# A change to a kernel

A Trainium2 kernel in raw Bass. Each change is traced through the code before it is run; then its result is given, and at the end why.

## The inputs

From the reference program:

~~~python
D_MODEL = 1024
BATCH = 1
SEQ = 256
DEPTH = 2
N_MIXERS = 2
RET_QK_DIM = 256
RET_HEADS = D_MODEL // RET_QK_DIM
RET_V_DIM = 2 * RET_QK_DIM
RET_QK = RET_HEADS * RET_QK_DIM
RET_V = RET_HEADS * RET_V_DIM
RET_CHUNK = 128
ROPE_BASE = 10000.0
DILATED_PAIRS = ((128, 1), (512, 4), (2048, 16))
ATT_GROUPS = 3
ATT_HEAD_DIM = 64
ATT_HEADS = D_MODEL // ATT_HEAD_DIM
ATT_GROUP_W = ATT_HEADS * ATT_HEAD_DIM
BAND_BLOCK = 128
NUM_BUCKETS = 32
MAX_DISTANCE = 2048
D_FF = ((8 * D_MODEL + 3 * 256 - 1) // (3 * 256)) * 256
DEEPNORM_ALPHA = (2 * DEPTH) ** 0.25
DEEPNORM_BETA = (8 * DEPTH) ** -0.25
LN_EPS = 1e-5
GN_EPS = 1e-5
GRID_W = 64
CTX_LEN = 256
N_EVEN = (DEPTH + 1) // 2
N_ODD = DEPTH // 2
C_HYENA = D_MODEL // 2
C_NA = D_MODEL - C_HYENA
NA_HEAD_DIM = 32
NA_HEADS = C_NA // NA_HEAD_DIM
NA_WIN_R = 8
NA_WIN_C = 16
NA_QB = 16
NA_BAND = NA_QB + NA_WIN_C
HYENA_ORDER = 2
HYENA_SHORT = 3
HYENA_EMB = 33
HYENA_BANDS = (HYENA_EMB - 1) // 2
HYENA_FILTER_HID = 64
def setup_inputs(seed=0):
    out = dict(first_inputs(seed))
    for name, value in second_inputs(seed + 1).items():
        if name != "x":
            out[name + "_2"] = value
    return out
def setup_inputs(seed=0):
    import zlib
    import numpy as np
    out = dict(_drawn_inputs(seed))
    spreads = {}
    factors = {'rel_bias': 2.976,
     'hy_f_b1_2': 2.698,
     'hy_f_b2_2': 2.713,
     'hy_f_freq_2': 8.0,
     'na_rpb_2': 2.863,
     'b_router_2': 2.837,
     'final_g_2': 8.535,
     'hy_short_b_2': 2.808}
    for name, (base, spread) in spreads.items():
        noise = np.random.default_rng([zlib.crc32(name.encode()), seed]).standard_normal(out[name].shape)
        drawn = base * np.exp(spread * noise) if base else spread * noise
        out[name] = __import__('jax').numpy.asarray(drawn.astype(out[name].dtype))
    for name, factor in factors.items():
        out[name] = (out[name] * factor).astype(out[name].dtype)
    return out
~~~

## The kernel

This version passes the check below. Parts that the changes do not touch are left out, as marked.

~~~python
from contextlib import ExitStack
import numpy as np
import concourse.bass as bass
from concourse import mybir
F32 = mybir.dt.float32
ALU = mybir.AluOpType
ACT = mybir.ActivationFunctionType
AX_X = mybir.AxisListType.X
P = 128
T = 256
TT = T // P
D = 1024
KD = D // P
# ... lines 14 to 20 left out
BANK = 512
NEG = -1.0e30
RH, RDK, RDV = 4, 256, 512
AG, AH, AHD = 3, 16, 64
# ... lines 25 to 28 left out
NH, NHD = 16, 32
# ... lines 30 to 32 left out
EXPERTS, FEXP = 8, 3584
# ... lines 34 to 75 left out
class Signal:
    def __init__(self, sem, stages, credits=0):
        self.sem = sem
        self.base = {}
        total = credits
        for name, count in stages:
            self.base[name] = total
            total += count
# ... lines 84 to 90 stand in the diff
TOKEN_BANK = (7, 7, 5, 7)
FORWARD_BANK = (5, 6, 5, 6)
BACK_BANK = (5, 6, 5, 5)
# ... lines 94 to 97 left out
def att_blocks(h):
    if h >= 12:
        return ()
    first = 9 * (h // 4 + 1) + (0, 3, 5, 7)[h % 4]
    return tuple(range(first, first + (3, 2, 2, 2)[h % 4]))
def build(nc, a, out):
    ctx = ExitStack()
    with ctx:
# ... lines 106 to 109 left out
        FR = mybir.dt.float32r
# ... lines 111 to 113 left out
        x_hi = sb("x_hi", [P, KD, T], FR)
        x_lo = sb("x_lo", [P, KD, T], FR)
        h_hi = sb("h_hi", [P, KD, T], FR)
        h_lo = sb("h_lo", [P, KD, T], FR)
        x_tok = sb("x_tok", [P, TT, D])
        work = sb("work", [P, TT, D])
# ... lines 120 to 128 left out
        mod = sb("mod", [P, 4, 24, 2])
        mod_a = sb("mod_a", [P, KD, 2])
        stat = sb("stat", [P, 64])
        router_w = sb("router_w", [P, KD, EXPERTS])
        router_b = sb("router_b", [P, EXPERTS])
        router_cols = sb("router_cols", [P, KD, 2 * EXPERTS], FR)
# ... lines 135 to 147 left out
        ps = ctx.enter_context(nc.psum_tensor("ps", [P, 8, BANK], F32))
        ident, rev, ones, tri, iota = (sq[:, i, :] for i in range(5))
# ... lines 150 to 159 left out
        def col(name, i, n=1):
            return cols[:, COL_AT[name] + i:COL_AT[name] + i + n]
# ... lines 162 to 171 left out
        def ada_acc(hl, j, ctx=0):
# ... lines 173 to 229 left out
        mod_tmp = hid[:, 0:2048].rearrange("p (k t) -> p k t", k=KD)
# ... lines 231 to 248 left out
        m_tok_hi = over_big("m_tok_hi", 4096, TT, D)
        m_tok_lo = over_big("m_tok_lo", 6144, TT, D)
# ... lines 251 to 253 left out
        gates_dram = nc.dram_tensor("gate_rows", [1, 4 * D], F32, kind="Internal").ap()
# ... lines 255 to 258 left out
        ada_step = sem("ada_step")
        ada_turned = sem("ada_turned")
        hi_ready = sem("hi_ready")
        split_ready = sem("split_ready")
        split_free = sem("split_free")
# ... lines 264 to 269 left out
        ln_in = sem("ln_in")
# ... lines 271 to 273 left out
        CUT = [("x0", 4), ("ret0", 4), ("ret1", 4), ("x1", 4), ("x2", 4), ("att", 4), ("x3", 4), ("m0", 4),
               ("mc", 4), ("hy", 4), ("nat", 2), ("m1", 4), ("m3", 4)]
        transposed = Signal(sem("transposed"), TR)
        fm_hi = Signal(sem("fm_hi"), CUT)
        fm_saved = Signal(sem("fm_saved"), CUT)
        x_kept = sem("x_kept")
        modulated = Signal(sem("modulated"), [("x1", 1), ("x3", 1), ("m0", 4), ("mc", 4), ("m1", 2), ("m2", 4), ("m3", 2)])
        act_modulated, mod_ready = sem("act_modulated"), sem("mod_ready")
# ... lines 282 to 287 left out
        x_summed = Signal(sem("x_summed"), [(n, 2) for n in ("mix", "ffn2", "fourier", "moe")])
        tile_summed = Signal(sem("tile_summed"), [(n, 1) for n in
                             ("ret_out", "ffn0", "att_out", "ffn1", "mix_out", "ffn2", "fourier")])
        acc_read = Signal(sem("acc_read"), [(n, 4) for n in
# ... lines 292 to 318 left out
        ada_saved = sem("ada_saved")
# ... lines 320 to 341 left out
        router_cut = sem("router_cut")
# ... lines 343 to 345 left out
        routed, route_exp = sem("routed"), sem("route_exp")
        route_var = sem("route_var")
        dve_step, act_step = sem("dve_step"), sem("act_step")
        def used(stage, n):
            return SPLIT + 2 * (FIRST_BLOCK[stage] + n) + 2
        block = ctx.enter_context(nc.Block())
        @block.sync
        def _(sp):
# ... lines 354 to 452 left out
            sp.dma_start(out[0:P, :], work[:, 0, :]).then_inc(out_done, 16)
            for half in range(2):
                c = slice(half * BANK, half * BANK + BANK)
                sp.wait_ge(x_ready.sem, x_ready.after("fin", 1 + half))
                sp.dma_start(out[P:2 * P, c], work[:, 1, c]).then_inc(out_done, 16)
            sp.wait_ge(out_done, 48)
        @block.gpsimd
        def _(pool):
# ... lines 461 to 470 left out
            def load_modulation(hl, first=0, end=12):
                for b in range(first, end):
                    n = 12 * hl + b
                    if n >= ADA_SLOTS:
                        pool.wait_ge(ada_used, n - ADA_SLOTS + 1)
                    c0 = (hl % 2) * 3 * D + b // 4 * D
                    k0 = 2 * (b % 4)
                    pool.dma_start(ada_raw[:, n % ADA_SLOTS, :, :], ada[:, hl // 2, k0:k0 + 2, c0:c0 + D]
                                   ).then_inc(ada_in[n % ADA_SLOTS], 16)
            def save_gate(hl):
# ... lines 481 to 487 stand in the diff
            def load_gate(hl, used_by):
                pool.wait_ge(*used_by)
                pool.dma_start(ln_gb[:, 0, :], gates_dram[0, hl * D:(hl + 1) * D].partition_broadcast(P)
                               ).then_inc(ln_in, 16)
                bias = a["b_ada_2"][hl // 2, (hl % 2) * 3072 + 2048:(hl % 2) * 3072 + 3072]
                pool.dma_start(ln_gb[:, 1, :], bias.partition_broadcast(P)).then_inc(ln_in, 16)
            def load_ln(n):
                if n == 2:
                    pool.wait_ge(x_ready.sem, x_ready.after("x2", 1))
                elif n:
                    pool.wait_ge(x_kept, 2 if n == 1 else 4)
                pool.dma_start(ln_gb[:, 0, :], a["ln_gain"][n // 2, n % 2, :].partition_broadcast(P)
                               ).then_inc(ln_in, 16)
                pool.dma_start(ln_gb[:, 1, :], a["ln_bias"][n // 2, n % 2, :].partition_broadcast(P)
                               ).then_inc(ln_in, 16)
# ... lines 503 to 520 left out
            pool.wait_ge(fm_saved.sem, fm_saved.after("att", 3))
# ... lines 522 to 534 left out
            pool.wait_ge(fm_saved.sem, fm_saved.after("mc", 3))
# ... lines 536 to 544 left out
            load_gate(0, (fm_saved.sem, fm_saved.after("nat", 1)))
            pool.dma_start(f_cs, a["fourier"][:, 0:4, :]).then_inc(aux["fourier_in"], 16)
            pool.dma_start(f_sin, a["fourier"][:, 4, :]).then_inc(aux["fourier_in"], 16)
            load_modulation(2, 0, ADA_SLOTS)
            load_gate(1, (x_summed.sem, x_summed.after("mix", 1)))
# ... lines 550 to 552 left out
            load_gate(2, (x_summed.sem, x_summed.after("ffn2", 1)))
            save_gate(3)
            load_gate(3, (x_summed.sem, x_summed.after("fourier", 1)))
            pool.dma_start(final_g, a["final_g_2"].partition_broadcast(P)).then_inc(aux["final_g"], 16)
        @block.tensor
        def _(pe):
            mm = nc.tensor.matmul
# ... lines 560 to 571 left out
            def x_all(k):
                return x_hi[:, k, :], x_lo[:, k, :]
# ... lines 574 to 588 left out
            def zero_products(n):
                for _ in range(n):
                    mm(ps[:, 7, :], m_zero[:, 0:P], m_zero, start=True, stop=True)
# ... lines 592 to 594 left out
            def tile_turned(stage, src, t):
                pe.wait_ge(x_ready.sem, x_ready.after(stage, t))
                for b in range(2):
                    for c in range(4):
                        last = nc.tensor.transpose(ps[:, 2 * t + b, c * P:(c + 1) * P],
                                                   src[:, t, (4 * b + c) * P:(4 * b + c + 1) * P], ident)
                    last.then_inc(transposed.sem, 1)
            def project_wide(stage, n, g, tiles, shift=0, after_quarter=None, banks=None, after_half=None, after_third=None):
# ... lines 603 to 608 left out
                for q in range(4):
                    hi, lo = (v.rearrange("p (k w) -> p k w", k=2) for v in half_block(stage, n + q // 2, q % 2))
                    for t, tile in enumerate(tiles):
                        for k in range(2):
                            kk = 2 * q + k
                            bank = 2 + (base + g + t + shift) % 6 if banks is None else banks[t]
# ... lines 615 to 645 left out
            def glu(stage, units, odd, tiles, lhs, at=HERE, per_item=0, after_first=None, in_second=None,
# ... lines 647 to 679 left out
                def turn(u, at, width=4):
# ... lines 681 to 754 left out
            def modulation(hl, stage, parts=range(24), unit=5, steps=None, bank=None):
                bank = 4 + hl % 2 if bank is None else bank
                pe.wait_ge(silu_done.sem, silu_done.after(stage, unit))
                pe.wait_ge(ada_step, steps or (40, 64, 88, 112)[hl])
                for f in parts:
                    c = slice(f % 8 * P, (f % 8 + 1) * P)
                    last = mm(ps[:, bank, 2 * f:2 * f + 1], ada_acc(hl, f // 8)[:, c], ones[:, 0:1],
                              start=True, stop=True)
                    if hl == 0 and f < 16:
                        last = mm(ps[:, bank, 2 * f + 1:2 * f + 2], ada_acc(hl, f // 8, 1)[:, c], ones[:, 0:1],
                                  start=True, stop=True)
                last.then_inc(ada_turned, 1)
# ... lines 767 to 790 left out
            def ret_values(h):
                pe.wait_ge(st_saved, h + 1)
                pe.wait_ge(proj_saved.sem, proj_saved.after("ret_in", 8 + 2 * h + 1))
                for t in range(TT):
# ... lines 795 to 797 left out
                    bank = 1 + u % 3
# ... lines 799 to 846 left out
            def att_block(n):
                part, bank = n % 9 // 3, 6 + n % 2
# ... lines 849 to 883 left out
            def att_mix(h, it):
# ... lines 885 to 889 left out
                both = psf[:, at:at + 2 * AHD].rearrange("p (a c) -> p a c", a=2)
# ... lines 891 to 1010 left out
            def modulated_input(stage):
                transposes(stage, work, KD, ready=stage)
# ... lines 1013 to 1124 left out
            def nat_mix(h, it):
# ... lines 1126 to 1129 left out
                both = psf[:, at:at + 2 * NHD].rearrange("p (a c) -> p a c", a=2)
# ... lines 1131 to 1166 left out
            pe.wait_ge(fm_saved.sem, fm_saved.after("hy", 3))
            wait_acc("mix_out")
            accumulate("mix_out", 0, x_tile, 0, True, False)
            pe.wait_ge(nat_scaled, TT)
            transposes("nat", work, 4, first_bank=6)
            accumulate("mix_out", 1, x_tile, 2, False, False)
            pe.wait_ge(fm_saved.sem, fm_saved.after("nat", 0))
            accumulate("mix_out", 2, x_tile, 4, False, False)
            pe.wait_ge(fm_saved.sem, fm_saved.after("nat", 1))
            accumulate_last("mix_out", 3, x_tile, 6)
            glu("ffn2", 5, True, TT, x_tile, src="m1", rows=work)
# ... lines 1178 to 1180 left out
            pe.wait_ge(ada_saved, 4)
            pe.wait_ge(gate_kept, 1)
            pe.wait_ge(aux["fourier_in"], 32)
            for g in range(4):
                pe.wait_ge(modulated.sem, modulated.after("m2", g))
# ... lines 1186 to 1193 left out
            for d in range(KD):
# ... lines 1195 to 1197 left out
                for part in range(2):
                    for t in range(TT):
# ... lines 1200 to 1202 left out
                        last = mm(ps[:, 4 + q, (d % 2) * T:(d % 2 + 1) * T], waves, turns,
# ... lines 1204 to 1206 left out
            wait_acc("fourier")
            for b in range(3):
                pe.wait_ge(proj_saved.sem, proj_saved.after("four_y", b))
# ... lines 1210 to 1229 stand in the diff
                        pe.wait_ge(m_tok_saved, q + 1)
                    for c in range(4):
                        k = 4 * (q % 2) + c
# ... lines 1233 to 1245 stand in the diff
            mm(ps[:, 4, 8:16], ones, m0, start=True, stop=False)
# ... lines 1247 to 1253 stand in the diff
                    for t in range(TT):
                        last = mm(psf[:, bank * BANK + k * P:bank * BANK + (k + 1) * P], src[:, t, k * P:(k + 1) * P], m_sel[:, t, :],
                                  start=t == 0, stop=t == TT - 1)
                last.then_inc(gathered, 1)
            def scatter(nth, stop=False):
                pe.wait_ge(yc_ready, nth + 1)
                for t in range(TT):
                    for half in range(2):
                        bank = (2, 3, 5, 7)[2 * t + half]
                        c = slice(half * 512, half * 512 + 512)
                        rows = m_selt[:, t * P:(t + 1) * P]
                        mm(ps[:, bank, :], rows, m_yc_hi[:, c], start=False, stop=False)
                        last = mm(ps[:, bank, :], rows, m_yc_lo[:, c], start=False, stop=stop)
# ... lines 1267 to 1306 left out
        def _(act):
            steps = [0]
            def link(ins):
                steps[0] += 1
                ins.then_inc(act_step, 1)
                act.wait_ge(act_step, steps[0])
            def ahead(stage, n, at=HERE, halves=(0, 1)):
                b = FIRST_BLOCK[stage] + n + AHEAD
                act.wait_ge(landed[SLOT_OF[b]],
                            at.plus(LANDING[b], 32 if b < FIRST_BLOCK["moe"] else 16, 112))
                for h in halves:
                    m = 2 * (b) + h
                    act.wait_ge(split_free, at.plus(m + 1, 12, 84))
                    nc.scalar.activation(w_hi[:, m % SPLIT, :], raw(SLOT_OF[b])[:, h * HALF:(h + 1) * HALF], ACT.Copy
                                         ).then_inc(hi_ready, 1)
            def save_fm(stage, n, first_bank=0, k0=0, hi=x_hi, rows=as_rows):
                for q in range(n):
                    act.wait_ge(transposed.sem, transposed.after(stage, q))
                    nc.scalar.activation(rows(hi[:, k0 + 2 * q:k0 + 2 * q + 2, :]),
                                         ps[:, first_bank + q % 4, :].rearrange("p (a i) -> p a i", i=P), ACT.Copy
                                         ).then_inc(fm_hi.sem, 1)
            def save_modulated(stage, hi=x_hi):
                for q in range(4):
                    act.wait_ge(modulated.sem, modulated.after(stage, q))
                    nc.scalar.activation(hi[:, 2 * q:2 * q + 2, :], mod_tmp[:, 2 * q:2 * q + 2, :], ACT.Copy
                                         ).then_inc(fm_hi.sem, 1)
            turns = [0]
            def tile_modulated(stage, t, b):
                q = 2 * t + b
                act.wait_ge(transposed.sem, transposed.after(stage, q))
                for i in range(4):
                    c = 4 * b + i
                    if stage in NORM_OF:
                        bias, scale = col("ln_b", 8 * NORM_OF[stage] + c), col("ln_g", 8 * NORM_OF[stage] + c)
                    else:
                        bias, scale = mod[:, int(stage[1]), c, 0:1], mod_a[:, c, 1:2]
                    ins = nc.scalar.activation(mod_tmp[:, c, t * P:(t + 1) * P], ps[:, q, i * P:(i + 1) * P],
                                               ACT.Identity, bias=bias, scale=scale)
                ins.then_inc(act_modulated, 1)
                turns[0] += 1
                return turns[0]
            def tile_modulated_high(stage, t, b, turn=None):
                if turn:
                    act.wait_ge(act_modulated, turn)
                else:
                    act.wait_ge(modulated.sem, modulated.after(stage, 0 if stage in NORM_OF else t))
                c = slice(4 * b, 4 * b + 4)
                nc.scalar.activation(x_hi[:, c, t * P:(t + 1) * P], mod_tmp[:, c, t * P:(t + 1) * P], ACT.Copy
                                     ).then_inc(fm_hi.sem, 1)
            def root(stage, tiles=range(TT)):
                for t in tiles:
                    act.wait_ge(moments.sem, moments.after(stage, t))
                    nc.scalar.activation(stat[:, 20 + t:21 + t], stat[:, 16 + t:17 + t], ACT.Sqrt
                                         ).then_inc(roots.sem, 1)
# ... lines 1361 to 1388 stand in the diff
                    ready(t)
                    square(src, t, work[:, t, :])
                root(stage)
            def glu(stage, units, odd, tiles, at=HERE, per_item=0, after_turn=None, in_second=None,
# ... lines 1393 to 1397 left out
                def high(u, at, width=4):
                    act.wait_ge(h_turned.sem, at.plus(h_turned.after(stage, u), 1, per_item))
                    src = psf[:, 6 * BANK:6 * BANK + width * tiles * P].rearrange("p (f t) -> p f t", f=width)
                    nc.scalar.activation(h_hi[:, 0:width, 0:tiles * P], src, ACT.Copy).then_inc(h_high.sem, 1)
                def silu(u, n, at, width=512):
                    act.wait_ge(split_free, at.plus(used(stage, n), 12, 84))
# ... lines 1404 to 1457 left out
            for nb in range(8):
# ... lines 1459 to 1465 left out
                for t in range(TT):
                    dst = (r_v if nb < 4 else r_gate)[:, t, (nb % 4) * BANK:(nb % 4 + 1) * BANK]
# ... lines 1468 to 1475 left out
            tile_modulated_high("x1", 0, 0, tile_modulated("x1", 0, 0))
            root("ln0", (1,))
            tile_modulated_high("x1", 0, 1, tile_modulated("x1", 0, 1))
            tile_modulated_high("x1", 1, 0)
            ahead("ret_out", 7)
            tile_modulated_high("x1", 1, 1, tile_modulated("x1", 1, 1))
# ... lines 1482 to 1486 left out
            def att_high(n):
# ... lines 1488 to 1494 left out
                if part == 0:
                    ins = nc.scalar.activation(turned(a_q_hi, quad, g), src.rearrange("p (a i) -> p a i", i=P), ACT.Copy,
                                               scale=AHD ** -0.5)
# ... lines 1498 to 1552 left out
            tile_modulated_high("x3", 0, 0, tile_modulated("x3", 0, 0))
            root("ln2", (1,))
            tile_modulated_high("x3", 0, 1, tile_modulated("x3", 0, 1))
            tile_modulated_high("x3", 1, 0)
            ahead("att_out", 3)
            tile_modulated_high("x3", 1, 1, tile_modulated("x3", 1, 1))
# ... lines 1559 to 1587 left out
            def x_of(stage, n):
                def ready(t):
                    act.wait_ge(x_summed.sem, x_summed.after(stage, t))
                return ready
# ... lines 1592 to 1626 left out
            def z_middle(i):
                ahead("w_in", 6 + i)
                act.wait_ge(split_free, used("w_in", 6 + i))
                for f in range(2):
                    c = 2 * i + f
                    ins = nc.scalar.activation(z[:, c, :], ps[:, Z_BANK[i], f * T:(f + 1) * T], ACT.Identity,
                                               bias=col("short_b", c), scale=col("short_w", 3 * c + 1))
# ... lines 1634 to 1662 left out
            act.wait_ge(split_free, used("w_in", 5))
            for t in range(4):
                nc.scalar.activation(n_v[:, 0, t, :], in_bank(6 + t), ACT.Copy).then_inc(in_hi, 1)
# ... lines 1666 to 1682 left out
            for t in range(TT):
                act.wait_ge(x_summed.sem, x_summed.after("mix", t))
                square(x_tok, t, work[:, t, :])
                root("m1", (t,))
            act.wait_ge(mod_ready, ACT_STAGE["m1"] + 1)
            tile_modulated_high("m1", 0, 0)
            tile_modulated_high("m1", 0, 1, tile_modulated("m1", 0, 1))
            tile_modulated_high("m1", 1, 0)
            ahead("mix_out", 3)
            tile_modulated_high("m1", 1, 1, tile_modulated("m1", 1, 1))
            glu("ffn2", 5, True, TT)
            rms("m2", x_tok, x_of("ffn2", 0))
            act.wait_ge(ada_turned, 5)
            nc.scalar.activation(mod[:, 2, 16:24, 0], ps[:, 5, 32:48].rearrange("p (f c) -> p f c", c=2)[:, :, 0], ACT.Copy
                                 ).then_inc(gate_kept, 1)
            ahead("ffn2", 32)
            for q in range(8):
                act.wait_ge(banked.sem, banked.after("four_a", q))
                src = ps[:, 4 + q % 4, 0:2 * HALF_WAVES].rearrange("p (a n) -> p a n", a=2)
                dst = f_a[:, q % 2, q // 2, :].rearrange("p (d a n) -> p d a n", d=2, a=2)
                nc.scalar.activation(dst[:, 0, :, :], src[:, :, 0:P], ACT.Copy)
                nc.scalar.activation(dst[:, 1, :, ::-1], src[:, :, 1:HALF_WAVES], ACT.Copy).then_inc(proj_saved.sem, 1)
            for q in range(4):
                act.wait_ge(banked.sem, banked.after("four_y", q))
                nc.scalar.activation(x_hi[:, 2 * q:2 * q + 2, :], ps[:, 4 + q, :], ACT.Copy
# ... lines 1708 to 1728 stand in the diff
                                     ).then_inc(m_g_saved, 1)
            def item_high(nth):
                act.wait_ge(m_g_saved, 2 * nth - 1)
                nc.scalar.activation(x_hi[:, :, 0:P], m_g[:, 0, :, :], ACT.Copy).then_inc(m_x_high, 1)
            act.wait_ge(gathered, 1)
            nc.scalar.activation(x_hi[:, :, 0:P], psf[:, 0:2 * BANK].rearrange("p (k s) -> p k s", k=KD), ACT.Copy
                                 ).then_inc(m_g_saved, 1)
            act.wait_ge(gathered, 2)
            act.wait_ge(m_g_saved, 1)
# ... lines 1738 to 1743 stand in the diff
                at = At(None, e)
                def next_high():
                    act.wait_ge(split_free, at.plus(used("moe", 37), 0, 84))
# ... lines 1747 to 1750 left out
                nc.scalar.activation(stat[:, 27:28], ones[:, 0:1], ACT.Silu)
                def weighted_high():
                    act.wait_ge(split_free, at.plus(used("moe", 41), 0, 84))
                    act.wait_ge(scattered, e + 1)
                    act.wait_ge(sel_kept, e + 2)
                    nc.scalar.activation(m_yc_hi[:, :], ps[:, 0:2, :].rearrange("p b n -> p (b n)"), ACT.Copy,
                                         scale=m_gate).then_inc(yc_high, 1)
# ... lines 1758 to 1760 left out
            for t in range(TT):
                act.wait_ge(x_summed.sem, x_summed.after("moe", t))
                square(x_tok, t, work[:, t, :])
                act.wait_ge(moments.sem, moments.after("fin", t))
                nc.scalar.activation(stat[:, 20 + t:21 + t], stat[:, 16 + t:17 + t], ACT.Sqrt).then_inc(roots.sem, 1)
        @block.vector
        def _(dve):
            V = nc.vector
            steps = [0]
            def link(ins):
                steps[0] += 1
                ins.then_inc(dve_step, 1)
                dve.wait_ge(dve_step, steps[0])
            V.memset(stat[:, 5:6], 0.0).then_inc(split_free, SPLIT)
# ... lines 1775 to 1777 left out
            V.memset(stat[:, 4:5], 0.0).then_inc(acc_read.sem, 4)
            def ahead(stage, n, at=HERE, halves=(0, 1)):
                b = FIRST_BLOCK[stage] + n + AHEAD
                for h in halves:
                    m = 2 * (b) + h
                    dve.wait_ge(hi_ready, at.plus(m + 1, 12, 84))
                    V.tensor_tensor(w_lo[:, m % SPLIT, :], raw(SLOT_OF[b])[:, h * HALF:(h + 1) * HALF],
                                    w_hi[:, m % SPLIT, :].bitcast(F32), ALU.subtract).then_inc(split_ready, 1)
            def save_fm(stage, n, first_bank=0, k0=0, rows=as_rows, hi=x_hi, lo=x_lo):
                for q in range(n):
                    dve.wait_ge(fm_hi.sem, fm_hi.after(stage, q))
                    V.tensor_tensor(rows(lo[:, k0 + 2 * q:k0 + 2 * q + 2, :]),
                                    ps[:, first_bank + q % 4, :].rearrange("p (a i) -> p a i", i=P),
                                    rows(hi[:, k0 + 2 * q:k0 + 2 * q + 2, :]).bitcast(F32), ALU.subtract
                                    ).then_inc(fm_saved.sem, 1)
            def tile_low(stage, t, b):
                q = 2 * t + b
                dve.wait_ge(fm_hi.sem, fm_hi.after(stage, q))
                c, i = slice(4 * b, 4 * b + 4), slice(t * P, (t + 1) * P)
                V.tensor_tensor(x_lo[:, c, i], mod_tmp[:, c, i], x_hi[:, c, i].bitcast(F32), ALU.subtract
                                ).then_inc(fm_saved.sem, 1)
# ... lines 1799 to 1815 left out
            def layer_norm(stage, xs, n, acc, alpha=ALPHA, by_tile=False, beside=None):
# ... lines 1817 to 1821 left out
                def moment(t):
                    dve.wait_ge(acc_read.sem, acc_read.after(stage, 2 * t + 1))
# ... lines 1824 to 1835 left out
                dve.wait_ge(tile_summed.sem, tile_summed.after(stage))
                add(0)
                moment(0)
                if by_tile:
# ... lines 1840 to 1845 left out
                    dve.wait_ge(split_free, acc)
# ... lines 1847 to 1858 left out
                dve.wait_ge(split_free, acc)
                add(1)
                moment(1)
                dve.wait_ge(ln_in, 32 * (n + 1))
                normalise(0)
                normalise(1)
                dve.wait_ge(x_ready.sem, x_ready.after(xs, 1))
            def rms_moments(stage, tiles=range(TT)):
                for t in tiles:
                    dve.wait_ge(squares.sem, squares.after(stage, t))
                    V.tensor_scalar(stat[:, 16 + t:17 + t], stat[:, 24 + t:25 + t], 1.0 / D, RMS_EPS, ALU.mult,
                                    ALU.add).then_inc(moments.sem, 1)
            def rms_scale(stage, src, dst, tiles=range(TT)):
                for t in tiles:
                    dve.wait_ge(roots.sem, roots.after(stage, t))
                    link(V.reciprocal(stat[:, 22 + t:23 + t], stat[:, 20 + t:21 + t]))
                    ins = V.tensor_scalar(dst[:, t, :], src[:, t, :], stat[:, 22 + t:23 + t], None, ALU.mult)
                    if stage == "fin":
                        link(ins)
                        ins = V.tensor_tensor(dst[:, t, :], dst[:, t, :], ln_gb[:, 0, :], ALU.mult)
                    ins.then_inc(x_ready.sem, 1)
            def modulate(stage, src, hl, which, hi, lo):
# ... lines 1881 to 1894 stand in the diff
                                              mod_a[:, c, 1:2], mod[:, hl, c, which:which + 1], ALU.mult, ALU.add)
                    ins.then_inc(modulated.sem, 1)
# ... lines 1897 to 1906 stand in the diff
                    dve.wait_ge(fm_saved.sem, fm_saved.after(stage, 3))
            def residual(stage, xs, acc, hl):
                dve.wait_ge(ln_in, 32 * (5 + hl))
                link(V.tensor_tensor(ln_gb[:, 0, :], ln_gb[:, 0, :], ln_gb[:, 1, :], ALU.add))
                for t in range(TT):
                    if t == 0:
                        dve.wait_ge(tile_summed.sem, tile_summed.after(stage))
                    else:
                        dve.wait_ge(split_free, acc)
                    for half in range(2):
                        c = slice(half * 512, half * 512 + 512)
                        V.tensor_tensor(work[:, t, c], ps[:, 2 * t + half, :], ln_gb[:, 0, c], ALU.mult
                                        ).then_inc(acc_read.sem, 1)
                    dve.wait_ge(acc_read.sem, acc_read.after(stage, 2 * t + 1))
# ... lines 1921 to 1968 stand in the diff
                n = 12 * hl + b
                dve.wait_ge(ada_in[n % ADA_SLOTS], 16 * (n // ADA_SLOTS + 1))
                if done[0]:
                    dve.wait_ge(ada_step, done[0])
                acc, c = ada_acc(hl, b // 4, ctx), silu_c[:, kk, ctx:ctx + 1]
# ... lines 1974 to 1980 left out
                if i % 2 and (ctx or hl or b >= 8):
# ... lines 1982 to 2017 left out
            def filter_sizes():
                both = y_abs[:, :, :, :].rearrange("p t (o s) c -> p t o s c", o=2)
# ... lines 2020 to 2045 left out
            def glu(stage, units, odd, tiles, at=HERE, per_item=0, in_first=None, after_first=None,
# ... lines 2047 to 2056 left out
                def hidden(u, n, at, width=512):
                    dve.wait_ge(split_free, at.plus(used(stage, n), 12, 84))
# ... lines 2059 to 2098 left out
                    ahead(stage, n + 1, at, (0,))
                    in_last()
                    ahead(stage, n + 1, at, (1,))
# ... lines 2102 to 2108 stand in the diff
                    c = slice(first, min(end, 16))
                    ins = V.tensor_tensor(mod[:, hl, c, 0:n], src[:, c, 0:n],
                                          b_ada[:, hl, c].unsqueeze(2).broadcast_to([P, c.stop - first, n]), ALU.add)
                if end == 24:
                    ins = V.tensor_copy(mod[:, hl, 16:24, 0:1], src[:, 16:24, 0:1])
                ins.then_inc(ada_saved, 1)
                dve.wait_ge(ada_saved, part)
# ... lines 2116 to 2363 left out
            def conv_low(half):
                for c in (2 * half, 2 * half + 1):
                    dve.wait_ge(fm_hi.sem, fm_hi.after("hy", c))
                    dve.wait_ge(conv_out, 4 + c + 1)
                    V.tensor_tensor(x_lo[:, c, :], z[:, c, :], x_hi[:, c, :].bitcast(F32), ALU.subtract
                                    ).then_inc(fm_saved.sem, 1)
# ... lines 2370 to 2400 left out
            for h in range(NH):
# ... lines 2402 to 2409 left out
                elif h in FORWARD_HEAD:
                    conv_spectrum(FORWARD_HEAD.index(h))
                elif h in BACK_HEAD:
# ... lines 2413 to 2420 left out
            for t in range(TT):
                w = work[:, t, 0:HC].rearrange("p (h c) -> p h c", h=NH)
                V.tensor_tensor(w, w, a_stat[:, 4 + t, :].unsqueeze(2).broadcast_to([P, NH, NHD]), ALU.mult
                                ).then_inc(nat_scaled, 1)
# ... lines 2425 to 2431 stand in the diff
            modulate("m2", x_tok, 2, 0, None, None)
            ahead("ffn2", 32)
            for q in range(4):
                dve.wait_ge(four_hi, q + 1)
                c = slice(2 * q, 2 * q + 2)
                V.tensor_tensor(x_lo[:, c, :], ps[:, 4 + q, :]
                                .rearrange("p (k t) -> p k t", k=2), x_hi[:, c, :].bitcast(F32), ALU.subtract
                                ).then_inc(proj_saved.sem, 1)
            ahead("fourier", 0)
# ... lines 2441 to 2450 left out
            ahead("fourier", 1)
            for half in range(2):
                c = slice(half * BANK, half * BANK + BANK)
# ... lines 2454 to 2466 stand in the diff
            logit, mask = route[:, :, 0, :], route[:, :, 1, :]
            link(V.tensor_tensor(logit, ps[:, 5, 0:2 * EXPERTS].rearrange("p (t e) -> p t e", t=TT),
                                 router_b[:, :].unsqueeze(1).broadcast_to([P, TT, EXPERTS]), ALU.add))
# ... lines 2470 to 2486 left out
            link(ins)
            first, second = stat[:, 52:54], stat[:, 54:56]
            for c in range(2):
# ... lines 2490 to 2496 stand in the diff
            link(V.tensor_scalar(item_pos[:, :, 0:EXPERTS], r_later, -1.0, None, ALU.add))
            pos_rows = item_pos[:, :, :].rearrange("p t e -> p (t e)")
            for t in range(TT):
# ... lines 2500 to 2537 left out
            link(V.reduce_sum(item_gate[:, :, EXPERTS:ITEMS - 1], r_slots, AX_X))
            dve.wait_ge(gathered, 2)
            V.tensor_copy(x_lo[:, 0:4, 0:P], ps[:, 6, :].rearrange("p (k s) -> p k s", k=4)).then_inc(m_x_cut, 1)
# ... lines 2541 to 2546 stand in the diff
            gate_flat = item_gate[:, :, :].rearrange("p t e -> p (t e)")
            def select(at_item):
# ... lines 2549 to 2557 left out
            def item_low(nth):
                dve.wait_ge(m_g_saved, 2 * nth)
                V.tensor_copy(x_lo[:, :, 0:P], m_g[:, 1, :, :]).then_inc(m_x_cut, 1)
            with dve.Fori(0, count) as e:
# ... lines 2562 to 2568 left out
                def finish():
                    dve.wait_ge(split_free, at.plus(used("moe", 37), 0, 84))
# ... lines 2571 to 2582 left out
            dve.wait_ge(ln_in, 32 * 8)
# ... lines 2584 to 2590 left out
            def summed_rows(t):
                V.tensor_tensor(x_tok[:, t, :], x_tok[:, t, :], work[:, t, :], ALU.add).then_inc(x_summed.sem, 1)
# ... lines 2593 to 2700 left out
    ins = {n: nc.dram_tensor(f"in_{n}", v.shape, _mybir.dt.float32, kind="ExternalInput").ap()
           for n, v in arrays.items()}
# ... lines 2703 to 2706 left out
~~~

## The check

Each version is built for the chip and then run in the instruction-level simulator with its race detector on. The run must end, and the outputs must be finite and agree with the reference within bounds. A version can fail by a data race, a semaphore race, a deadlock, NaN or inf, wrong values, a read of memory that it has not written, or a refusal by the build. The simulator fills memory that was never written with NaN and refuses most reads of bytes that still belong to an earlier tile. The race detector takes semaphore waits and drains, with what follows from them, as order. Queue order serves between TensorE's matmuls and transposes, except in the row-tile case below; on another engine it does not order a compute instruction's write after an earlier compute instruction's read, whatever the distance. It also counts as data races, when nothing orders them, two engines on one PSUM bank and 32-partition quadrant, reads included; two matmuls from different row tiles of one tiling mode into one bank and quadrant; and two Pool instructions in which different Q7 cores both read or both write the same 16 partitions, the cores being counted from each operand's start partition. A wait on an engine's compute instruction covers its earlier compute instructions. Most reads of SBUF or PSUM bytes last written under another tensor's name are refused, padding included.

## Change 1, to the kernel above

~~~diff
--- before.py
+++ after.py
@@ -84,7 +84,6 @@
     def after(self, stage, k=0):
         return self.base[stage] + k + 1
 ACT_STAGE = {"m1": 0, "m3": 1}
-ACT_TURNS = {"x1": 0, "x3": 3, "m1": 6, "m3": 8}
 NORM_OF = {"x1": 0, "x3": 2}
 QUAD_BANK = (6, 7, 6, 5)
 Z_BANK = (5, 6, 7, 5, 7, 7)
@@ -481,7 +480,7 @@
                 if hl == 2:
                     pool.wait_ge(gate_kept, 1)
                 else:
-                    pool.wait_ge(ada_saved, (2, 3, None, 5)[hl])
+                    pool.wait_ge(ada_saved, (2, 3, None, 6)[hl])
                 pool.dma_start(gates_dram[0, hl * D:(hl + 1) * D].rearrange("(k p) -> p k", p=P),
                                mod[:, hl, 16:24, 0], allow_slow_non_contiguous=True).then_inc(aux["gates_out"], 16)
                 pool.wait_ge(aux["gates_out"], 16 * (hl + 1))
@@ -1210,20 +1209,13 @@
                 accumulate("fourier", b, x_tile, 2 * b, b == 0, False)
             pe.wait_ge(proj_saved.sem, proj_saved.after("four_y", 3))
             accumulate_last("fourier", 3, x_tile, 6)
-            modulation(3, "ffn2")
+            modulation(3, "ffn2", range(16))
             pe.wait_ge(yc_ready, 1)
-            zero_products(5)
-            modulated_input("m3")
-            zero_products(3)
-            pe.wait_ge(router_cut, 2)
-            pe.wait_ge(ada_saved, 5)
-            for k in range(KD):
-                if k % 2 == 0:
-                    pe.wait_ge(fm_saved.sem, fm_saved.after("m3", k // 2))
-                for part in range(2):
-                    last = mm(ps[0:2 * EXPERTS, 4, 0:T], router_cols[:, k, :], x_all(k)[part],
-                              start=part == 0 and k == 0, stop=part == 1 and k == KD - 1)
-            last.then_inc(routed, 1)
+            zero_products(1)
+            tile_turned("m3", work, 0)
+            modulation(3, "ffn2", range(16, 24))
+            tile_turned("m3", work, 1)
+            zero_products(6)
             def token_rows(part, src, first=0, end=4):
                 for q in range(first, end):
                     if part:
@@ -1233,13 +1225,25 @@
                         last = nc.tensor.transpose(ps[:, q, c * P:(c + 1) * P],
                                                    src[:, k, q // 2 * P:(q // 2 + 1) * P].bitcast(F32), ident)
                     last.then_inc(m_tok_turned, 1)
-            token_rows(0, x_hi, 0, 1)
+            pe.wait_ge(fm_saved.sem, fm_saved.after("m3", 1))
+            token_rows(0, x_hi, 0, 2)
+            pe.wait_ge(router_cut, 2)
+            pe.wait_ge(ada_saved, 6)
+            for k in range(KD):
+                if k % 4 == 0:
+                    pe.wait_ge(fm_saved.sem, fm_saved.after("m3", 2 + k // 4))
+                for part in range(2):
+                    last = mm(ps[0:2 * EXPERTS, 4, 0:T], router_cols[:, k, :], x_all(k)[part],
+                              start=part == 0 and k == 0, stop=part == 1 and k == KD - 1)
+            last.then_inc(routed, 1)
+            token_rows(0, x_hi, 2, 3)
             pe.wait_ge(logits_kept, 1)
             for t in range(TT):
                 last = mm(ps[:, 5, t * EXPERTS:(t + 1) * EXPERTS], logits_t[:, t * P:(t + 1) * P],
                           both_parts[0:2 * EXPERTS, :], start=True, stop=True)
             last.then_inc(routed, 1)
-            token_rows(0, x_hi, 1, 4)
+            token_rows(0, x_hi, 3, 4)
+            token_rows(1, x_lo, 0, 2)
             pe.wait_ge(ranked, 1)
             m0, m1 = route[:, 0, 1, :], route[:, 1, 1, :]
             mm(ps[:, 4, 0:8], tri, m0, start=True, stop=True)
@@ -1247,7 +1251,7 @@
             mm(ps[:, 4, 8:16], tri, m1, start=False, stop=True)
             mm(ps[:, 4, 16:24], ones, m0, start=True, stop=False)
             mm(ps[:, 4, 16:24], ones, m1, start=False, stop=True).then_inc(routed, 1)
-            token_rows(1, x_lo)
+            token_rows(1, x_lo, 2, 4)
             def gather(part, nth, bank=0):
                 src = (m_tok_hi, m_tok_lo)[part]
                 for k in range(KD):
@@ -1361,28 +1365,6 @@
             def square(src, t, junk):
                 nc.scalar.activation(junk, src[:, t, :], ACT.Square, accum_out=stat[:, 24 + t:25 + t]
                                      ).then_inc(squares.sem, 1)
-            def modulated_parts(stage):
-                hl = int(stage[1])
-                def odd(q):
-                    act.wait_ge(transposed.sem, transposed.after(stage, q))
-                    for c in (2 * q, 2 * q + 1):
-                        ins = nc.scalar.activation(mod_tmp[:, c, :], ps[:, q, (c % 2) * T:(c % 2 + 1) * T], ACT.Identity,
-                                                   bias=mod[:, hl, c, 0:1], scale=mod_a[:, c, 1:2])
-                    ins.then_inc(act_modulated, 1)
-                def high(q):
-                    if q % 2:
-                        act.wait_ge(act_modulated, ACT_TURNS[stage] + q // 2 + 1)
-                    else:
-                        act.wait_ge(modulated.sem, modulated.after(stage, q // 2))
-                    nc.scalar.activation(x_hi[:, 2 * q:2 * q + 2, :], mod_tmp[:, 2 * q:2 * q + 2, :], ACT.Copy
-                                         ).then_inc(fm_hi.sem, 1)
-                act.wait_ge(mod_ready, ACT_STAGE[stage] + 1)
-                odd(1)
-                high(0)
-                high(1)
-                odd(3)
-                high(2)
-                high(3)
             def rms(stage, src, ready):
                 nc.scalar.activation(stat[:, 26:27], ones[:, 0:1], ACT.Sqrt)
                 for t in range(TT):
@@ -1708,21 +1690,32 @@
                                      ).then_inc(four_hi, 1)
             act.wait_ge(aux["router"], 32)
             nc.scalar.activation(router_cols[:, :, 0:EXPERTS], router_w[:, :, :], ACT.Copy).then_inc(router_cut, 1)
-            for b in range(3):
+            for b in range(2):
                 ahead("fourier", b)
-            rms("m3", x_tok, x_of("fourier", 0))
-            ahead("fourier", 3)
-            modulated_parts("m3")
-            def token_rows(part, dst):
-                for q in range(4):
+            nc.scalar.activation(stat[:, 26:27], ones[:, 0:1], ACT.Sqrt)
+            for t in range(TT):
+                act.wait_ge(x_summed.sem, x_summed.after("fourier", t))
+                square(x_tok, t, work[:, t, :])
+                root("m3", (t,))
+            act.wait_ge(mod_ready, ACT_STAGE["m3"] + 1)
+            turn = tile_modulated("m3", 0, 1)
+            tile_modulated_high("m3", 0, 0)
+            tile_modulated_high("m3", 0, 1, turn)
+            turn = tile_modulated("m3", 1, 1)
+            tile_modulated_high("m3", 1, 0)
+            tile_modulated_high("m3", 1, 1, turn)
+            def token_rows(part, dst, first=0, end=4):
+                for q in range(first, end):
                     act.wait_ge(m_tok_turned, 4 * part + q + 1)
                     nc.scalar.activation(dst[:, q // 2, q % 2 * BANK:(q % 2 + 1) * BANK], ps[:, q, :], ACT.Copy
                                          ).then_inc(m_tok_saved, 1)
+            token_rows(0, m_tok_hi, 0, 2)
             nc.scalar.activation(stat[:, 28:29], ones[:, 0:1], ACT.Exp)
-            token_rows(0, m_tok_hi)
+            token_rows(0, m_tok_hi, 2, 4)
+            token_rows(1, m_tok_lo, 0, 2)
             act.wait_ge(route_var, 1)
             nc.scalar.activation(stat[:, 50:52], stat[:, 48:50], ACT.Exp).then_inc(route_exp, 1)
-            token_rows(1, m_tok_lo)
+            token_rows(1, m_tok_lo, 2, 4)
             def keep(part, nth):
                 act.wait_ge(gathered, 2 * nth - 1 + part)
                 nc.scalar.activation(m_g[:, part, :, :].rearrange("p k s -> p (k s)"), psf[:, 0:2 * BANK], ACT.Copy
@@ -1738,6 +1731,8 @@
             nc.scalar.activation(x_lo[:, 4:8, 0:P], ps[:, 7, :].rearrange("p (k s) -> p k s", k=4), ACT.Copy
                                  ).then_inc(m_x_high, 1)
             nc.scalar.activation(stat[:, 28:29], ones[:, 0:1], ACT.Silu)
+            for b in range(2, 4):
+                ahead("fourier", b)
             act.wait_ge(table_ready, 1)
             count = act.value_load(table[0:1, ITEMS - 1:ITEMS], min_val=EXPERTS, max_val=ITEMS - 1)
             with act.Fori(0, count) as e:
@@ -1881,14 +1876,11 @@
                 g = col("norm_g", hl * 8, 8)
                 link(V.tensor_scalar(mod_a[:, :, 0], mod[:, hl, 8:16, which], 1.0, None, ALU.add))
                 link(V.tensor_tensor(mod_a[:, :, 1], mod_a[:, :, 0], g, ALU.mult))
-                both = stage in ACT_STAGE
-                if both:
-                    V.memset(stat[:, 29:30], 0.0).then_inc(mod_ready, 1)
                 if stage != "mc":
                     rms_moments(stage)
                     rms_scale(stage, src, work)
                 dst = f_x if hi is None else mod_tmp
-                for q in range(0, 4, 2 if both else 1):
+                for q in range(4):
                     dve.wait_ge(transposed.sem, transposed.after(stage, q))
                     for c in (2 * q, 2 * q + 1):
                         ins = V.tensor_scalar(dst[:, c, :], ps[:, q, (c % 2) * T:(c % 2 + 1) * T],
@@ -1897,10 +1889,7 @@
                 if hi is not None:
                     for q in range(4):
                         dve.wait_ge(fm_hi.sem, fm_hi.after(stage, q))
-                        if not both:
-                            dve.wait_ge(modulated.sem, modulated.after(stage, q))
-                        elif q % 2 == 0:
-                            dve.wait_ge(modulated.sem, modulated.after(stage, q // 2))
+                        dve.wait_ge(modulated.sem, modulated.after(stage, q))
                         c = slice(2 * q, 2 * q + 2)
                         V.tensor_tensor(lo[:, c, :], mod_tmp[:, c, :], hi[:, c, :].bitcast(F32), ALU.subtract
                                         ).then_inc(fm_saved.sem, 1)
@@ -1921,48 +1910,51 @@
                     V.tensor_tensor(x_tok[:, t, :], x_tok[:, t, :], work[:, t, :], ALU.add
                                     ).then_inc(x_summed.sem, 1)
                 dve.wait_ge(x_summed.sem, x_summed.after(xs, 1))
-            def mixer_residual():
-                g = col("norm_g", 8, 8)
-                dve.wait_ge(ln_in, 32 * 5)
+            def gate_rows(hl):
+                dve.wait_ge(ln_in, 32 * (5 + hl - 1))
                 link(V.tensor_tensor(ln_gb[:, 0, :], ln_gb[:, 0, :], ln_gb[:, 1, :], ALU.add))
-                link(V.tensor_scalar(mod_a[:, :, 0], mod[:, 1, 8:16, 0], 1.0, None, ALU.add))
-                link(V.tensor_tensor(mod_a[:, :, 1], mod_a[:, :, 0], g, ALU.mult))
+            def modulation_factors(hl):
+                link(V.tensor_scalar(mod_a[:, :, 0], mod[:, hl, 8:16, 0], 1.0, None, ALU.add))
+                link(V.tensor_tensor(mod_a[:, :, 1], mod_a[:, :, 0], col("norm_g", 8 * hl, 8), ALU.mult))
                 V.memset(stat[:, 29:30], 0.0).then_inc(mod_ready, 1)
+            def residual_by_tile(acc_stage, xs, stage, last, factors, between):
+                hl = int(stage[1])
                 def weighted(t):
                     for half in range(2):
                         c = slice(half * 512, half * 512 + 512)
                         V.tensor_tensor(work[:, t, c], ps[:, 2 * t + half, :], ln_gb[:, 0, c], ALU.mult
                                         ).then_inc(acc_read.sem, 1)
-                    dve.wait_ge(acc_read.sem, acc_read.after("mix_out", 2 * t + 1))
+                    dve.wait_ge(acc_read.sem, acc_read.after(acc_stage, 2 * t + 1))
                 def summed(t):
                     V.tensor_tensor(x_tok[:, t, :], x_tok[:, t, :], work[:, t, :], ALU.add
                                     ).then_inc(x_summed.sem, 1)
-                    dve.wait_ge(x_summed.sem, x_summed.after("mix", t))
+                    dve.wait_ge(x_summed.sem, x_summed.after(xs, t))
                 def modulate_first(t):
-                    dve.wait_ge(transposed.sem, transposed.after("m1", 2 * t))
+                    dve.wait_ge(transposed.sem, transposed.after(stage, 2 * t))
                     for c in range(4):
                         ins = V.tensor_scalar(mod_tmp[:, c, t * P:(t + 1) * P], ps[:, 2 * t, c * P:(c + 1) * P],
-                                              mod_a[:, c, 1:2], mod[:, 1, c, 0:1], ALU.mult, ALU.add)
+                                              mod_a[:, c, 1:2], mod[:, hl, c, 0:1], ALU.mult, ALU.add)
                     ins.then_inc(modulated.sem, 1)
-                    dve.wait_ge(modulated.sem, modulated.after("m1", t))
-                dve.wait_ge(tile_summed.sem, tile_summed.after("mix_out"))
+                    dve.wait_ge(modulated.sem, modulated.after(stage, t))
+                dve.wait_ge(tile_summed.sem, tile_summed.after(acc_stage))
                 weighted(0)
                 summed(0)
-                dve.wait_ge(split_free, used("mix_out", 3))
+                dve.wait_ge(split_free, last)
                 weighted(1)
-                rms_moments("m1", (0,))
+                rms_moments(stage, (0,))
                 summed(1)
-                rms_scale("m1", x_tok, work, (0,))
-                rms_moments("m1", (1,))
+                rms_scale(stage, x_tok, work, (0,))
+                rms_moments(stage, (1,))
+                factors()
                 modulate_first(0)
-                rms_scale("m1", x_tok, work, (1,))
-                tile_low("m1", 0, 0)
+                rms_scale(stage, x_tok, work, (1,))
+                tile_low(stage, 0, 0)
                 modulate_first(1)
-                tile_low("m1", 0, 1)
-                tile_low("m1", 1, 0)
-                ahead("mix_out", 3)
-                tile_low("m1", 1, 1)
-                dve.wait_ge(fm_saved.sem, fm_saved.after("m1", 3))
+                tile_low(stage, 0, 1)
+                tile_low(stage, 1, 0)
+                between()
+                tile_low(stage, 1, 1)
+                dve.wait_ge(fm_saved.sem, fm_saved.after(stage, 3))
             done = [0]
             def ada_add(hl, i, ctx=0):
                 b, kk = i // 2, 2 * (i // 2 % 4) + i % 2
@@ -2102,7 +2094,7 @@
             dve.wait_ge(consts_in, 32)
             b_ada = cols[:, COL_AT["b_ada"]:COL_AT["b_ada"] + 96].rearrange("p (l f) -> p l f", l=4)
             def save_modulation(hl, part, first=0, end=24, bank=None):
-                dve.wait_ge(ada_turned, 6 if part == 5 else part)
+                dve.wait_ge(ada_turned, part + 1 if part >= 5 else part)
                 n = 1 if hl else 2
                 src = ps[:, 4 + hl % 2 if bank is None else bank, 0:48].rearrange("p (f c) -> p f c", c=2)
                 if first < 16:
@@ -2425,7 +2417,9 @@
             save_fm("nat", 2, first_bank=6, k0=4, rows=reversed_rows)
             for b in range(3):
                 ahead("mix_out", b)
-            mixer_residual()
+            gate_rows(1)
+            modulation_factors(1)
+            residual_by_tile("mix_out", "mix", "m1", used("mix_out", 3), lambda: None, lambda: ahead("mix_out", 3))
             glu("ffn2", 5, True, TT, beside=ada_ffn2)
             residual("ffn2", "ffn2", used("ffn2", 32), 1)
             save_modulation(2, 4, 0, 16)
@@ -2454,13 +2448,15 @@
                 V.tensor_copy(m_yc_hi[:, c], m_none)
                 V.tensor_copy(m_yc_lo[:, c], m_none)
             V.tensor_copy(m_selt[:, :], m_none[:, 0:T]).then_inc(sel_kept, 1)
-            ahead("fourier", 2)
             dve.wait_ge(router_cut, 1)
             V.tensor_tensor(router_cols[:, :, EXPERTS:], router_w[:, :, :],
                             router_cols[:, :, 0:EXPERTS].bitcast(F32), ALU.subtract).then_inc(router_cut, 1)
-            residual("fourier", "fourier", used("fourier", 3), 2)
-            save_modulation(3, 5)
-            modulate("m3", x_tok, 3, 0, x_hi, x_lo)
+            gate_rows(3)
+            def factors_m3():
+                save_modulation(3, 5, 0, 16)
+                modulation_factors(3)
+            residual_by_tile("fourier", "fourier", "m3", used("fourier", 3), factors_m3, lambda: None)
+            save_modulation(3, 6, 16, 24)
             dve.wait_ge(routed, 1)
             V.tensor_copy(logits_t, ps[0:2 * EXPERTS, 4, 0:T]).then_inc(logits_kept, 1)
             dve.wait_ge(routed, 2)
@@ -2490,7 +2486,6 @@
                 ins = V.reduce_sum((first, second)[c], r_masked[:, :, c, :], AX_X)
             link(ins)
             V.tensor_tensor(stat[:, 48:50], second, first, ALU.subtract).then_inc(route_var, 1)
-            ahead("fourier", 3)
             dve.wait_ge(routed, 3)
             link(V.scalar_tensor_tensor(r_later, ps[:, 4, 0:2 * EXPERTS].rearrange("p (t e) -> p t e", t=TT), 1.0, mask,
                                         ALU.add, ALU.mult))
@@ -2541,6 +2536,8 @@
             dve.wait_ge(m_x_cut, 1)
             dve.wait_ge(m_g_saved, 1)
             V.memset(stat[:, 3:4], 0.0).then_inc(m_g_saved, 1)
+            for b in range(2, 4):
+                ahead("fourier", b)
             dve.wait_ge(table_ready, 1)
             count = dve.value_load(table[0:1, ITEMS - 1:ITEMS], min_val=EXPERTS, max_val=ITEMS - 1)
             pos_flat = item_pos[:, :, :].rearrange("p t e -> p (t e)")
~~~

### Trace

1. The hunks in order.
 - `ACT_TURNS` goes.
 - `save_gate(3)` waits `ada_saved` 6, not 5.
 - PE: `modulation(3, ...)` is split into `range(16)` and `range(16, 24)`. `tile_turned("m3", work, t)` replaces `modulated_input`. The router product (bank 4) and `token_rows` (banks 0 to 3) are reordered.
 - ACT: `modulated_parts` goes. m3 uses `tile_modulated` and `tile_modulated_high`, token copies are split, and `ahead("fourier", 2..3)` moves to before the item loop.
 - DVE: `modulate` loses its `both` branch. `mixer_residual` becomes `gate_rows`, `modulation_factors` and `residual_by_tile`. `save_modulation` waits `part + 1` for part >= 5. m3 saves parts 5 and 6, and the `ahead` calls move.

2. `ACT_TURNS` and the turn counter. `turns[0]` counts calls of `tile_modulated`: x1 three, x3 three, m1 two, so m3 yields 9 and 10. Before the change, m3 began at 8 completed turns. The counts agree, and the printed code uses the deleted dictionary only in the deleted `modulated_parts`.

3. Modulation counts. Before, part 5 waited for `ada_turned` 6, because hl 2 takes two turns and ACT waits 5 for the second. Now the first hl-3 call gives 6 and the second gives 7. `save_modulation(3, 5, 0, 16)` waits 6 and `save_modulation(3, 6, 16, 24)` waits 7. `ada_saved` reaches 5, then 6. `save_gate(3)` reads `mod[:, 3, 16:24, 0]`, which is written by part 6, and waits 6. The counts close.

4. Can the split deadlock? PE issues `modulation(3, "ffn2", range(16))` straight after `accumulate_last`, needing only `silu_done` and `ada_step`. DVE's `factors()` needs `ada_turned` 6 from it. PE's `tile_turned("m3", work, 0)` needs `x_ready.after("m3", 0)`, which DVE raises in `rms_scale(stage, x_tok, work, (0,))` before `factors()`. The second PE call does not wait on `ada_saved`. There is no cycle.

5. Which bank do the split calls use? In `modulation`, `bank = 4 + hl % 2 if bank is None else bank` gives 5 for hl 3 in both calls. The first writes columns 0, 2, ..., 30 of bank 5, the second columns 32, 34, ..., 46, all on 128 partitions. `save_modulation` takes `src = ps[:, 4 + hl % 2 if bank is None else bank, 0:48]`, also bank 5, and for part 5 reads `src[:, c, 0:n]` with c 0 to 15. The columns are disjoint, but bank and quadrants are the same. The PSUM page of the Trainium skill says that TensorE writing and VectorE reading one bank and quadrant collide even at disjoint columns. Order between the part-5 read and the second call's writes is therefore required.

6. The PE side of that order. After the first call PE runs `pe.wait_ge(yc_ready, 1)`, `zero_products(1)` (bank 7), then `tile_turned("m3", work, 0)`. Its only wait is `pe.wait_ge(x_ready.sem, x_ready.after(stage, t))` with t = 0; it transposes into banks 0 and 1. The second `modulation` waits only `silu_done.after("ffn2", 5)` and `ada_step` at 112. Both belong to work before this DVE read: `silu_done` to ffn2, and `ada_step` was already at 112 for the first call. Matmuls into bank 5 follow at once.

7. The DVE side. `residual_by_tile` runs `rms_scale(stage, x_tok, work, (0,))`, whose `ins.then_inc(x_ready.sem, 1)` is the first m3 count. Then comes `rms_moments(stage, (1,))`, which waits for ACT's square of tile 1, and only then `factors()`, that is `save_modulation(3, 5, 0, 16)`. So the bank-5 read comes after the increment that PE waits for. The signal showing the read done is `ada_saved` 5, and PE waits on `ada_saved` only at `pe.wait_ge(ada_saved, 6)`, after the second call.

8. Could another wait close it? The x_ready count for tile 1 comes from `rms_scale(..., (1,))`, after `factors()`, and would cover the read. PE waits for it in `tile_turned("m3", work, 1)`, which is issued after the second `modulation`. In the reverse direction DVE waits `ada_turned` 6, met by the first call alone, so it need not see the second call finish. The two accesses are unordered in both directions. By contrast the hl-2 gate part is read by ACT from `ps[:, 5, 32:48]`, while hl 2's default bank is 4, so that split used two banks. The suspicion stands: an unordered PE write and DVE read of bank 5.

9. Tile-0 and tile-1 transposes against the accumulators. `weighted(0)` reads banks 0 and 1, `weighted(1)` banks 2 and 3, and both precede `rms_scale(..., (0,))` on DVE with a wait on `acc_read`. `tile_turned` writes these banks after `x_ready`. This closes.

10. `token_rows(0, x_hi, 0, 2)` overwrites banks 0 and 1 after `fm_saved.after("m3", 1)`. DVE's `tile_low(0, 0)` and `tile_low(0, 1)` give counts 1 and 2, each behind `fm_hi`, hence behind ACT's read of bank 1, and DVE's read of bank 0 behind `modulated`. Rows of tile 0 are then complete in `x_hi`. Closed.

11. Router product. For k 0 to 3 PE waits `fm_saved.after("m3", 2)`, for k 4 to 7 count 3. `tile_low` order (0,0), (0,1), (1,0), (1,1) makes these the last of each half. Later, `token_rows(0, x_hi, 2, 3)` and `(3, 4)` reuse banks 2 and 3 behind that. Closed.

12. `gate_rows(1)` waits 32 * 5 and `gate_rows(3)` waits 32 * 7; the old lines waited 32 * 5 and `32 * (5 + 2)`. The m3 entry of `modulated` has two counts, met by two `modulate_first` calls. The moved `ahead` pairs exist on both ACT and DVE with equal n. The item weights are consumed in the loop that follows, so no wait is stranded by what is printed.

13. Weighing. Semaphore counts, bank reuse of 0 to 3 and the turn order hold. The only fault found is the second hl-3 `modulation` writing bank 5 with no wait on the DVE read of `save_modulation(3, 5, 0, 16)`. All deciding lines are printed. Since the detector judges by order and not by timing, it should be reported on any schedule. The forecast is a PSUM bank data race between TensorE and VectorE.

Verdict before the run: it fails with a data race (chance of passing: 4 in 100).

### Result

The version failed with a data race.

~~~text
PsumBankConflict: PSUM bank conflict (core 0): PE WRITE(ps) and the earlier DVE READ(ps) both use PSUM bank 5, partitions 0-31, and nothing orders them: the earlier instruction is DVE instruction #1339 and engine PE is only synchronized with DVE instructions through #1337.
Prior Instruction I-15995 : DVE TensorTensor wait:S[ada_turned]>=6 out=[dt.float32@mod_set+144:[[192, 128], [2, 16]]] in=[dt.float32@ps_set+2560:[[4096, 128], [2, 16]], dt.float32@cols_set+88:[[268, 128], [1, 16]]] op=AluOpType.add  update:S[ada_saved]++1
Current Instruction I-10142 :  PE Matmult wait:S[ada_step]>=112 out=[dt.float32@ps_set+2592:[[4096, 128], [1, 1]]] in=[dt.float32@sq_set+256:[[640, 128], [1, 1]], dt.float32@big_set+18432:[[20032, 128], [1, 128]]] start_tensor_calc=True stop_tensor_calc=True tile_size=(128, 128) tile_position=(0, 0) 
~~~

## Trying a fix

Steps 5 to 8 found it: the DVE read at `ps_set+2560` is the part-5 save, which raises `ada_saved`, and the PE write at `ps_set+2592` is column 32, the second `modulation`. PE is synchronized only through #1337, short of #1339. PE must wait for `ada_saved` 5 before that call.

~~~diff
--- before.py
+++ after.py
@@ -1214,4 +1214,5 @@
             zero_products(1)
             tile_turned("m3", work, 0)
+            pe.wait_ge(ada_saved, 5)
             modulation(3, "ffn2", range(16, 24))
             tile_turned("m3", work, 1)
~~~

Count 5 comes from the very instruction that reads columns 0 to 31 of bank 5, so the second call now follows it. DVE reaches that save with `ada_turned` 6 and ACT's moments of tile 1, neither of which needs the second call or the tile-1 transposes, so no cycle appears. Count 6 needs `ada_turned` 7 and thus follows the new wait. The main risk is a second fault in the reordered token copies or moved `ahead` calls. Chance of passing: 80 in 100.

The patched version passed the check.

The run confirms that the wait for `ada_saved` 5 orders the two accesses; it was not run on a chip. The patch cures the fault. It gives up overlap of the second call with the part-5 save. The tile-1 transposes followed that save already, through the `x_ready` count for tile 1. "columns 0 to 31" should be the even columns 0 to 30. In "ACT's moments of tile 1", ACT supplies the squares; DVE computes the moments.

## Why change 1 failed

The rule is that disjoint columns do not separate two engines in one PSUM bank and quadrant. Before the change the hl-3 call was whole, and the next PE write into bank 5 came after `pe.wait_ge(ada_saved, 5)`.

On a chip the overlap is harmful: the PSUM page of the Trainium skill states that TensorE writing and VectorE reading one bank and quadrant at once raises an error and mostly spoils the read, disjoint columns included. Whether the timing would meet is not run.

The trace in hindsight. The forecast was right, by the right cause. Steps 5 to 7 decided it. Step 8 rightly dismissed the tile-1 `x_ready` wait as coming after the second call. Recounted: first call columns 0 to 30, second 32 to 46, turns 6 and 7, `ada_saved` 5 and 6, all as written. Step 12's "no wait is stranded by what is printed" rests on left-out consumers of the split weights; the patched version, which keeps those moves and passed, settles that doubt in the simulator. It also settles the reuse of banks 0 to 3 and the counts of steps 2, 3 and 11 there.

To carry over. When a group of matmuls is split and another engine reads the first part on its own, check that this read and the second part are ordered, in either direction, or that they use different PSUM banks or quadrants, since disjoint columns do not keep them apart.
